# A change to a kernel

A Trainium2 kernel in raw Bass. Each change is traced through the code before it is run; then its result is given, and at the end why.

## The inputs

From the reference program:

~~~python
D_MODEL = 1024
BATCH = 1
SEQ = 1024
DEPTH = 1
D_MIX = D_MODEL
HEAD_DIM = 64
D_HYENA = D_MIX // 2
D_FOURIER = D_MIX - D_HYENA
N_HYENA_HEADS = D_HYENA // HEAD_DIM
N_FOURIER_GROUPS = D_FOURIER // HEAD_DIM
N_MIX_HEADS = N_HYENA_HEADS + N_FOURIER_GROUPS
D_IN_PROJ = 3 * D_HYENA + D_FOURIER
SHORT_CONV = 3
FILTER_EMB = 33
FILTER_BANDS = (FILTER_EMB - 1) // 2
FILTER_ORDER = 64
N_INNER_MLPS = 2
DECAY_FAST_PCT = 0.3
DECAY_SLOW_PCT = 1.5
DECAY_TARGET = 1e-2
N_GROUPS = 4
EXPERTS_PER_GROUP = 8
N_EXPERTS = N_GROUPS * EXPERTS_PER_GROUP
TOP_K = 2
D_EXPERT = D_MODEL // 2
MOE_BLOCK = 128
EPS = 1e-6
CHUNK = 64
BAND_CHUNKS = 9
ATTN_HEADS = 8
ATTN_WIDTH = ATTN_HEADS * HEAD_DIM
POOL_WINDOWS = (2, 4, 8, 16)
POOL_GROUPS = len(POOL_WINDOWS)
POOL_WIDTH = D_MODEL // 2
POOL_GROUP_DIM = POOL_WIDTH // POOL_GROUPS
MAX_REL_DIST = 256
N_REL = 2 * MAX_REL_DIST + 1
D_FF = 2816
CONV_WIDTH = 3
N_BRANCH = 2
_drawn_inputs = setup_inputs
def setup_inputs(seed=0):
    out = dict(first_inputs(seed))
    for name, value in second_inputs(seed + 1).items():
        if name != "x":
            out[name + "_2"] = value
    return out
def setup_inputs(seed=0):
    import zlib
    import numpy as np
    out = dict(_drawn_inputs(seed))
    spreads = {}
    factors = {'f_b_in': 3.695,
     'f_freq': 3.945,
     'b_group': 5.377,
     'b_router': 4.203,
     'b_gate_2': 8.0,
     'rel_bias_2': 6.346,
     'conv_b_2': 6.838}
    for name, (base, spread) in spreads.items():
        noise = np.random.default_rng([zlib.crc32(name.encode()), seed]).standard_normal(out[name].shape)
        drawn = base * np.exp(spread * noise) if base else spread * noise
        out[name] = jnp.asarray(drawn.astype(out[name].dtype))
    for name, factor in factors.items():
        out[name] = (out[name] * factor).astype(out[name].dtype)
    return out
~~~

## The kernel

This version passes the check below. Parts that the changes do not touch are left out, as marked.

~~~python
from contextlib import ExitStack, contextmanager
import numpy as np
import concourse.bass as bass
from concourse import mybir
ALU = mybir.AluOpType
ACT = mybir.ActivationFunctionType
AX_X = mybir.AxisListType.X
F32 = mybir.dt.float32
I32 = mybir.dt.int32
F32R = mybir.dt.float32r
P = 128
SEQ = 1024
D = 1024
TT = SEQ // P
KT = D // P
BANK = 512
# ... lines 17 to 25 left out
JT = HALF // P
TWO_PI = 2.0 * np.pi
QUART = HALF // 2
GROUPS = 4
PER_GROUP = 8
# ... lines 31 to 38 left out
UNIT = 2 * D
OWN_SLOTS = 9
RAW_SLOTS = OWN_SLOTS + TT * D // UNIT
SPLIT_SLOTS = 4
# ... lines 43 to 49 left out
ORDER = tuple(b % GROUPS * PER_GROUP + b // GROUPS for b in range(EXPERTS))
UNITS = _units()
N_UNITS = len(UNITS)
UNIT_AT = {unit: n for n, unit in enumerate(UNITS)}
def in_at(b, i):
# ... lines 55 to 60 stand in the diff
BAND = 9 * CHUNK
KEYS = BAND + CHUNK
KEY_TILES = KEYS // P
REL = 256
EXT = P + KEYS - 1
WINDOWS = (2, 4, 8, 16)
D_FF = 2816
FT = D_FF // P
# ... lines 69 to 76 left out
for _name, _n in (("norm1_g", KT), ("conv_w", 3 * 3 * HT), ("conv_b", 3 * HT), ("f_bias", HT), ("mix_g", KT),
                  ("norm_mix_pre_2", KT), ("b_gate_2", 2 * KT), ("pool_scale_2", HT), ("norm_ffn_pre_2", KT),
                  ("conv_w_2", 3 * 2 * FT), ("conv_b_2", 2 * FT), ("f_b", 3), ("f_freq", 3)):
# ... lines 80 to 88 left out
        self.sem = sem
# ... lines 90 to 101 left out
    for _ in range(n):
        nc.tensor.matmul(out, m.ident[:], m.ones[:], start=True, stop=True)
class SplitRing:
    def __init__(self, nc, m, mem, name, slots, shape, raw, raw_in=None, first_raw=None, parts=None):
        self.nc = nc
        self.raw = raw
        self.first_raw = first_raw or raw
        self.high_part, self.rest_part = parts or [mem.enter_context(nc.sbuf_tensor(f"{name}_{part}", [P, slots] + shape, F32R))
                                                   for part in ("high", "rest")]
        self.raw_in = raw_in or [m.sem(f"{name}_raw_in{s}") for s in range(slots)]
        self.high_done = [m.sem(f"{name}_high_done{s}") for s in range(slots)]
        self.rest_done = [m.sem(f"{name}_rest_done{s}") for s in range(slots)]
# ... lines 114 to 116 left out
    def load(self, engine, s, use, source, first=False):
        if not first:
            engine.wait_ge(self.rest_done[s], use)
        engine.dma_start(self.place(s, use), source).then_inc(self.raw_in[s], 16)
    def high(self, act, s, use, first=False):
        act.wait_ge(self.raw_in[s], (use + 1) * 16)
        if not first:
            act.wait_ge(self.used[s], use)
        self.nc.scalar.activation(self.high_part[:, s], self.place(s, use), ACT.Copy).then_inc(self.high_done[s], 1)
    def rest(self, dve, s, use):
        dve.wait_ge(self.high_done[s], use + 1)
        self.nc.vector.tensor_tensor(self.rest_part[:, s], self.place(s, use), self.high_part[:, s].bitcast(F32), ALU.subtract) \
            .then_inc(self.rest_done[s], 1)
    def arrived(self, pe, s, use):
        pe.wait_ge(self.rest_done[s], use + 1)
    def parts(self, s, *at):
        return self.high_part[(slice(None), s) + at], self.rest_part[(slice(None), s) + at]
class WideProduct:
# ... lines 135 to 137 left out
        self.nc, self.xT, self.weight, self.raw, self.ps = nc, xT, weight, raw, ps
# ... lines 139 to 149 left out
    def weight_high(self, act, k):
        act.wait_ge(self.raw_in[k], 16)
        self.nc.scalar.activation(self.w[0][:, k, :], self.raw[k], ACT.Copy).then_inc(self.w_high, 1)
# ... lines 153 to 212 left out
def project_first(nc, m, A, hT, filt):
    with ExitStack() as mem:
        sem = m.sem
        S = 2
# ... lines 217 to 222 left out
        ps = mem.enter_context(nc.psum_tensor("proj_ps", [P, PAIRS, 2, BANK], F32))
# ... lines 224 to 233 left out
        sums, rms, rstd = (mem.enter_context(nc.sbuf_tensor(f"norm1_{part}", [P, TT], F32)) for part in ("sums", "rms", "rstd"))
# ... lines 235 to 239 left out
        scaled_done = sem("norm1_scaled_done")
        turned = sem("norm1_turned")
        full_done = sem("norm1_full_done")
        high_done = sem("norm1_high_done")
        out_done = sem("norm1_out_done")
        block = mem.enter_context(nc.Block())
# ... lines 246 to 283 left out
        def _(pe):
# ... lines 285 to 324 left out
            for t in range(TT):
                pe.wait_ge(scaled_done, t + 1)
# ... lines 327 to 351 left out
        def _(act):
            def leave(t):
                act.wait_ge(full_done, t + 1)
                nc.scalar.activation(hT[0][:, :, t * P:(t + 1) * P], full[:, t % 2, :, :], ACT.Copy).then_inc(high_done, 1)
            act.wait_ge(m.eps_set, 1)
            for t in range(TT):
# ... lines 358 to 360 left out
                nc.scalar.activation(squares, x[:, t, :], ACT.Square, accum_out=sums[:, t:t + 1]).then_inc(summed, 1)
# ... lines 362 to 392 left out
        def _(pool):
# ... lines 394 to 399 left out
            for t in range(TT):
                pool.wait_ge(high_done, t + 1)
# ... lines 402 to 411 left out
        def _(dve):
# ... lines 413 to 452 left out
            for t in range(TT):
# ... lines 454 to 458 left out
                nc.vector.tensor_scalar(scaled[:, t % 2, :], x[:, t, :], rstd[:, t:t + 1], None, ALU.mult).then_inc(scaled_done, 1)
# ... lines 460 to 499 left out
def transform_mixes(nc, m, A, filt):
    with ExitStack() as mem:
        def sb(name, shape, dt=F32):
            return mem.enter_context(nc.sbuf_tensor(name, shape, dt))
        sem = m.sem
        SLOTS = 4
# ... lines 506 to 514 left out
        ps = mem.enter_context(nc.psum_tensor("mix_ps", [P, 8, BANK], F32))
        flat = m.res[:].rearrange("p t d -> p (t d)")
# ... lines 517 to 562 left out
        normed = sem("head_normed0")
# ... lines 564 to 568 left out
        block = mem.enter_context(nc.Block())
# ... lines 570 to 588 left out
        def _(sp):
            for n in range(N_TILES):
                if n >= SLOTS:
                    sp.wait_ge(tab_used, n - SLOTS + 1)
                sp.dma_start(place(n), table_tile(n)).then_inc(tab_in[n % SLOTS], 16)
                if n >= BACK + 12:
                    if n == BACK + 12:
                        sp.wait_ge(v_done, 2)
                        sp.dma_start(head_rows, A["head_spread"]).then_inc(head_rows_in, 16)
                    load_w_out(sp, n - (BACK + 12))
                if n == 1:
                    sp.dma_start(pick[:], A["head_pick"]).then_inc(pick_in, 16)
                    sp.dma_start(pair[:], A["pair_table"].rearrange("p t c -> p (t c)")).then_inc(pair_in, 16)
            for k in range(N_TILES - (BACK + 12), KT):
                load_w_out(sp, k)
        @block.tensor
        def _(pe):
# ... lines 606 to 628 left out
            def odd(trig):
                data = lag_dif if trig else lag_sum
                for mirror in range(2):
                    turn = trig ^ mirror
                    pe.wait_ge(filt.tab_in[2 * turn + 1], 32)
                    for a in range(2):
                        for phase in range(2):
                            given = lag_neg[:, trig, a, :] if mirror and phase else data[:, JT + 2 * phase + a, :]
# ... lines 637 to 807 left out
        def _(pool):
            given = m.mixT[:, HT:2 * HT, :]
            pool.wait_ge(U_done, 1)
            nc.gpsimd.tensor_copy(folded[:, 0, :, 0, 0:1], given[:, :, 0:1])
            nc.gpsimd.memset(folded[:, 1, :, 0, 0:1], 0.0)
            for trig, op in enumerate((ALU.add, ALU.subtract)):
                last = nc.gpsimd.tensor_tensor(folded[:, trig, :, 0, 1:QUART], given[:, :, 2:HALF:2],
                                               given[:, :, SEQ - 2:HALF:-2], op)
            last.then_inc(fold_done, 1)
            for trig, op in enumerate((ALU.add, ALU.subtract)):
                last = nc.gpsimd.tensor_tensor(folded[:, trig, :, 1, :], given[:, :, 1:HALF:2],
                                               given[:, :, SEQ - 1:HALF:-2], op)
            last.then_inc(fold_done, 1)
        @block.vector
        def _(dve):
# ... lines 823 to 879 left out
            given = m.mixT[:, HT:2 * HT, :]
# ... lines 881 to 904 left out
def head_norm_route(nc, m, A):
    with ExitStack() as mem:
        def sb(name, shape, dt=F32):
            return mem.enter_context(nc.sbuf_tensor(name, shape, dt))
        sem = m.sem
# ... lines 910 to 917 left out
        sums = sb("norm2_sums", [P, TT])
        rms = sb("norm2_rms", [P, TT])
        norm_rstd = sb("norm2_rstd", [P, TT])
        raw = m.K[:].rearrange("p a b f c -> p (a b f c)").rearrange("p (n c) -> p n c", c=SEQ)
# ... lines 922 to 939 left out
        normed = sem("head_normed")
# ... lines 941 to 945 left out
        added = sem("w_out_added")
# ... lines 947 to 949 left out
        scaled_done = sem("norm2_scaled_done")
        turned = sem("norm2_turned")
        hT_done = sem("norm2_hT_done")
# ... lines 953 to 959 left out
        block = mem.enter_context(nc.Block())
# ... lines 961 to 982 left out
        def _(pool):
            nc.gpsimd.memset(router.w[:], 0.0).then_inc(router.blank, 1)
            pool.wait_ge(router.loaded, 112)
            pool.wait_ge(g_col_in, 16)
            nc.gpsimd.tensor_tensor(router.w[:, :, 0:NL], router.w[:, :, 0:NL],
                                    g_col[:].unsqueeze(2).to_broadcast([P, KT, NL]), ALU.mult).then_inc(router_scaled, 1)
        @block.tensor
        def _(pe):
# ... lines 991 to 1034 left out
            def logits_across(t):
# ... lines 1036 to 1041 left out
                H = P // 2
# ... lines 1043 to 1068 left out
        def _(act):
# ... lines 1070 to 1077 left out
            def norm(t):
# ... lines 1079 to 1115 left out
        def _(dve):
# ... lines 1117 to 1132 left out
            def add(t):
                dve.wait_ge(tile_done, t + 1)
                nc.vector.tensor_tensor(m.res[:, t, :].rearrange("p (h c) -> p h c", h=2),
                                        m.res[:, t, :].rearrange("p (h c) -> p h c", h=2),
                                        ps_w[:, t % 2, :, :], ALU.add).then_inc(added, 1)
# ... lines 1138 to 1141 left out
            def norm(t):
# ... lines 1143 to 1192 left out
def first_mixer(nc, m, A):
# ... lines 1194 to 1196 left out
    with nc.sbuf_tensor("K", [P, 2, 2, JT, BANK], F32) as m.K:
        with nc.sbuf_tensor("mixT", [P, KT, SEQ], F32) as m.mixT:
# ... lines 1199 to 1203 left out
            with nc.sbuf_tensor("zT", [P, HT, SEQ], F32) as m.zT:
                with nc.sbuf_tensor("hT1_high", [P, KT, SEQ], F32R) as high, \
                        nc.sbuf_tensor("hT1_rest", [P, KT, SEQ], F32R) as rest, ExitStack() as mem:
# ... lines 1207 to 1215 left out
        self.before = sb("before", [P, P])
# ... lines 1217 to 1224 left out
        self.loaded = m.sem("router_in")
# ... lines 1226 to 1239 left out
        self.up = A["w_up"][0].rearrange("e (p k) n -> e p (k n)", p=P)
# ... lines 1241 to 1246 left out
class ExpertWeights(ExpertSources):
# ... lines 1248 to 1254 left out
        self.raw = [m.early_raw[:, s, :] for s in range(len(self.FIRST))] + [own[:, s, :] for s in order] + [lent[:, s, :] for s in range(RAW_SLOTS - OWN_SLOTS)]
        self.raw_in = m.expert_raw_in
        self.high_done = m.sem("expert_high_done")
        self.rest_done = m.sem("expert_rest_done")
        self.used = m.sem("expert_unit_used")
    def add_parts(self, nc, mem):
        self.high_part = mem.enter_context(nc.sbuf_tensor("expert_high", [P, SPLIT_SLOTS, UNIT], F32R))
        self.rest_part = mem.enter_context(nc.sbuf_tensor("expert_rest", [P, SPLIT_SLOTS, UNIT], F32R))
# ... lines 1263 to 1270 left out
    def high(self, act, n):
        act.wait_ge(self.raw_in[n % RAW_SLOTS], 16 * (n // RAW_SLOTS + 1))
        if n >= SPLIT_SLOTS:
            act.wait_ge(self.used, n - SPLIT_SLOTS + 1)
        self.nc.scalar.activation(self.high_part[:, n % SPLIT_SLOTS, :], self.raw[n % RAW_SLOTS], ACT.Copy) \
            .then_inc(self.high_done, 1)
# ... lines 1277 to 1289 left out
class Rows:
    SLOTS = 3
    def __init__(self, nc, m, mem):
        self.nc, self.m = nc, m
        self.data = mem.enter_context(nc.sbuf_tensor("rows", [CAP, self.SLOTS, D], F32))
# ... lines 1295 to 1299 left out
def route(nc, m, A, router, weights, rows):
    with ExitStack() as mem:
        def sb(name, shape, dt=F32):
            return mem.enter_context(nc.sbuf_tensor(name, shape, dt))
        sem = m.sem
        before, idx, limits, ps = router.before, router.idx, router.limits, router.ps
# ... lines 1306 to 1320 left out
        placed_w = nc.alloc_sbuf_tensor_at("placed_weights", [P, 2, TT, listed_blocks], F32,
                                           offset=nc.sbuf_base + -nc.sbuf_base % 32)
# ... lines 1323 to 1361 left out
        block = mem.enter_context(nc.Block())
        @block.sync
        def _(sp):
            for s in range(2):
                sp.wait_ge(m.norm2_stored[s], 16 * TT // 2)
            sp.wait_ge(m.mixed_residual_stored, 16 * TT)
            for n in range(len(weights.FIRST), RAW_SLOTS):
                weights.load(sp, n)
# ... lines 1370 to 1390 left out
        def _(pool):
            nc.gpsimd.memset(paired[:, :, 0:1], 0.0)
            nc.gpsimd.memset(going_on[:, :, 0:1], 0.0)
            nc.gpsimd.memset(going_on[:, :, 1:TT + 1], 1.0).then_inc(scan_ready, 1)
            nc.gpsimd.memset(rows.data[:], 0.0).then_inc(rows.blank, 1)
            pool.wait_ge(rows.blank, 1)
            for s in range(2):
                pool.wait_ge(m.norm2_stored[s], 16 * TT // 2)
            pool.wait_ge(ids_done, 1)
            rows.take(pool, 0, m.row_ids[:, ORDER[0]:ORDER[0] + 1])
            pool.sem_inc(gather_begun, 1)
        @block.scalar
        def _(act):
            act.wait_ge(gdiff_done, 1)
            nc.scalar.activation(gexp[:], gdiff[:], ACT.Exp).then_inc(gexp_done, 1)
            act.wait_ge(diff_done, 1)
            nc.scalar.activation(ratio[:], diff[:], ACT.Exp).then_inc(ratio_done, 1)
            for n in range(SPLIT_SLOTS - 1):
                weights.high(act, n)
# ... lines 1410 to 1516 left out
        sem = m.sem
        S = 2
# ... lines 1519 to 1551 left out
        block = mem.enter_context(nc.Block())
# ... lines 1553 to 1871 left out
def project_second(nc, m, A, hT):
    with ExitStack() as mem:
        sem = m.sem
        S = 4
# ... lines 1876 to 1878 left out
        ring.raw = [m.res[:, s, :].rearrange("p (k c) -> p k c", k=KT) for s in range(2)] + [own_raw[:, s] for s in range(2)]
# ... lines 1880 to 1889 left out
        normed = sem("final_normed")
        scaled_done = sem("norm3_scaled_done")
        turned = sem("norm3_turned")
        high_done = sem("norm3_high_done")
        out_done = sem("norm3_out_done")
        kept = [sem(f"residual_kept{t}") for t in range(2)]
        others_kept = sem("residual_others_kept")
        PAD = max(WINDOWS)
        LONG = PAD + SEQ
        place = m.res[:].rearrange("p t d -> p (t d)")
        u = place[:, 2 * D:2 * D + 2 * LONG].rearrange("p (n c) -> p n c", n=2)
        sums = place[:, 5 * D:5 * D + 2 * LONG].rearrange("p (n c) -> p n c", n=2)
# ... lines 1902 to 1906 left out
        ps = mem.enter_context(nc.psum_tensor("qkvu_ps", [P, 4, 2, BANK], F32))
# ... lines 1908 to 1913 left out
        block = mem.enter_context(nc.Block())
# ... lines 1915 to 2102 left out
        def _(dve):
# ... lines 2104 to 2107 left out
            def final_norm(t):
# ... lines 2109 to 2111 left out
                nc.vector.scalar_tensor_tensor(out=m.res[:, t, :], in0=m.res[:, t, :], scalar=rstd[0][:, t:t + 1],
                                               in1=final_row, op0=ALU.mult, op1=ALU.mult).then_inc(normed, 1)
            def next_norm(t):
# ... lines 2115 to 2117 left out
                nc.vector.scalar_tensor_tensor(out=scaled[:, t % 2, :], in0=m.res[:, t, :], scalar=rstd[1][:, t:t + 1],
                                               in1=gamma_row, op0=ALU.mult, op1=ALU.mult).then_inc(scaled_done, 1)
            def leave(t):
                dve.wait_ge(high_done, t + 1)
# ... lines 2122 to 2160 left out
def band_attention(nc, m, A):
    with ExitStack() as mem:
        def sb(name, shape, dt=F32):
            return mem.enter_context(nc.sbuf_tensor(name, shape, dt))
        sem = m.sem
# ... lines 2166 to 2190 left out
        block = mem.enter_context(nc.Block())
# ... lines 2192 to 2194 left out
        def _(sp):
            for s in range(2):
                at = (4 * ATT // P + s * KT) * P
                sp.dma_start(m.gates_raw[s], A["w_in_2"][0].rearrange("(k p) n -> p k n", p=P)[:, :, at:at + P]) \
                    .then_inc(m.gates_in[s], 16)
# ... lines 2200 to 2254 left out
        def _(act):
# ... lines 2256 to 2260 left out
            def leave(n, b):
# ... lines 2262 to 2265 left out
                nc.scalar.activation(probT[:, n % 2, tiles, :].rearrange("p j q -> p (j q)"),
                                     ps_p[:, tiles.start * P:tiles.stop * P], ACT.Copy).then_inc(probT_done, 1)
# ... lines 2268 to 2276 left out
        def _(pool):
            for n in range(N):
                pool.wait_ge(inv_done, n + 1)
                if n >= 2:
                    pool.wait_ge(pv_mm, n - 1)
                for h in range(2):
                    last = nc.gpsimd.tensor_scalar(spread[:, n % 2, h, :], m.ones[:, 0:HEAD], inv[:, n, h:h + 1], None, ALU.mult)
                last.then_inc(spread_done, 1)
# ... lines 2285 to 2312 left out
def gated_mix(nc, m, A, hT):
    with ExitStack() as mem:
        def sb(name, shape, dt=F32):
            return mem.enter_context(nc.sbuf_tensor(name, shape, dt))
        sem = m.sem
        S = 2
# ... lines 2319 to 2342 left out
        block = mem.enter_context(nc.Block())
# ... lines 2344 to 2347 left out
        def _(sp):
            def gate_load(s, d):
                ring.load(sp, s, d, w2[:, :, bass.ds((d + (first_gate + s * KT)) * P, P)])
            def branch_load(s, d, first=False):
                if not first:
                    sp.wait_ge(branch_mm[s], d)
                sp.dma_start(w_raw[:, s, :, :], outs[s][:, :, bass.ds(d * P, P)]).then_inc(w_in[s], 16)
            for s in range(S):
                branch_load(s, 0, first=True)
            with sp.Fori(1, KT) as d:
                for s in range(S):
                    gate_load(s, d)
                for s in range(S):
                    branch_load(s, d)
            for k in range(2):
                sp.wait_ge(ring.rest_done[k], KT)
                sp.dma_start(m.w_o_raw[k], A["w_o_2"][0, k * P:(k + 1) * P, :]).then_inc(m.w_o_in[k], 16)
# ... lines 2365 to 2425 left out
        def _(dve):
# ... lines 2427 to 2431 left out
            def mix(d, last=False):
                branch_weights(d)
                if not last:
                    for s in range(S):
                        ring.rest(dve, s, d + 1)
                row = m.mixT[:, bass.ds(d, 1), :].rearrange("p o (h c) -> p (o h) c", h=2)
                def halves(data):
                    return data.rearrange("p (h c) -> p h c", h=2)
                dve.wait_ge(branch_mm[0], d + 1)
                dve.wait_ge(gate_out[0], d + 1)
                nc.vector.tensor_tensor(row, halves(gate[0]), ps_y[:, 0, :, :], ALU.mult).then_inc(branch_out[0], 1)
                dve.wait_ge(branch_mm[1], d + 1)
                dve.wait_ge(gate_out[1], d + 1)
                nc.vector.tensor_tensor(halves(gate[1]), halves(gate[1]), ps_y[:, 1, :, :], ALU.mult).then_inc(gated, 1)
                dve.wait_ge(branch_out[0], d + 1)
                dve.wait_ge(gated, d + 1)
                nc.vector.tensor_tensor(row, row, halves(gate[1]), ALU.add).then_inc(branch_out[1], 1)
# ... lines 2449 to 2459 left out
class PostNorm:
    def __init__(self, nc, m, mem, name, res):
        def sb(part, shape):
            return mem.enter_context(nc.sbuf_tensor(f"{name}_{part}", shape, F32))
        self.res = res
        self.squares = sb("squares", [P, D])
        self.sums = sb("sums", [P, TT])
# ... lines 2467 to 2471 left out
        self.res_in = m.sem(f"{name}_res_in")
# ... lines 2473 to 2476 left out
        self.added = m.sem(f"{name}_added")
    def scalar_part(self, nc, act, m, t, ps):
        if t:
            act.wait_ge(self.squared, t)
        nc.scalar.activation(self.squares[:].rearrange("p (h c) -> p h c", h=2), ps, ACT.Square,
                             accum_out=self.sums[:, t:t + 1]).then_inc(self.squared, 1)
        act.wait_ge(self.squared, t + 1)
        nc.scalar.activation(self.rms[:, t:t + 1], self.sums[:, t:t + 1], ACT.Sqrt, bias=m.eps[:], scale=1.0 / D) \
            .then_inc(self.rms_done, 1)
    def vector_part(self, nc, dve, m, t, ps, res_in=None):
        if t == 0:
            dve.wait_ge(self.gamma_in, 16)
        if res_in is not None:
            dve.wait_ge(res_in, 16)
        elif t == 0:
            dve.wait_ge(self.res_in, 16)
        dve.wait_ge(self.rms_done, t + 1)
        nc.vector.reciprocal(self.rstd[:, t:t + 1], self.rms[:, t:t + 1]).then_inc(self.rstd_done, 1)
        dve.wait_ge(self.rstd_done, t + 1)
        nc.vector.scalar_tensor_tensor(out=self.scaled[:, t % 2, :].rearrange("p (h c) -> p h c", h=2), in0=ps,
                                       scalar=self.rstd[:, t:t + 1],
                                       in1=self.gamma[:].rearrange("p (h c) -> p h c", h=2),
                                       op0=ALU.mult, op1=ALU.mult).then_inc(self.left_psum, 1)
        dve.wait_ge(self.left_psum, t + 1)
        nc.vector.tensor_tensor(self.res[:, t, :], self.res[:, t, :], self.scaled[:, t % 2, :], ALU.add) \
            .then_inc(self.added, 1)
def mix_output(nc, m, A, raw, blocks, up):
    with ExitStack() as mem:
        sem = m.sem
        norm = PostNorm(nc, m, mem, "mix_post", m.res)
        ps = mem.enter_context(nc.psum_tensor("w_o_ps", [P, 2, 2, BANK], F32))
        ps_t = mem.enter_context(nc.psum_tensor("norm4_ps", [P, 2, KT, P], F32))
        wide = WideProduct(nc, m, mem, "w_o", m.mixT, A["w_o_2"][0], raw, m.w_o_in, ps)
        sums, rms, rstd = (mem.enter_context(nc.sbuf_tensor(f"norm4_{part}", [P, TT], F32)) for part in ("sums", "rms", "rstd"))
        scaled = mem.enter_context(nc.sbuf_tensor("norm4_scaled", [P, 2, D], F32))
        squared = sem("norm4_squared")
        rms_done = sem("norm4_rms_done")
        rstd_done = sem("norm4_rstd_done")
        scaled_done = sem("norm4_scaled_done")
# ... lines 2516 to 2522 stand in the diff
        def _(sp):
            wide.load(sp)
            sp.dma_start(norm.gamma[:], A["norm_mix_post_2"].to_broadcast([P, D])).then_inc(norm.gamma_in, 16)
            for t in range(TT):
                sp.wait_ge(wide.w_rest, t + 1)
# ... lines 2528 to 2540 stand in the diff
                pe.wait_ge(scaled_done, t + 1)
                if t >= 2:
                    pe.wait_ge(hT_done, t - 1)
                for k in range(KT):
                    last = nc.tensor.transpose(ps_t[:, t % 2, k, :], scaled[:, t % 2, k * P:(k + 1) * P], m.ident[:])
                last.then_inc(turned, 1)
            for t in range(TT):
                wide.tile_product(pe, t, norm.left_psum, t - 1, between=None if t == 0 else lambda: turn(t - 1))
            turn(TT - 1)
        @block.scalar
        def _(act):
            def second_norm(t):
                act.wait_ge(norm.added, t + 1)
                act.wait_ge(norm.squared, t + 1)
                nc.scalar.activation(norm.squares[:], m.res[:, t, :], ACT.Square, accum_out=sums[:, t:t + 1]) \
                    .then_inc(squared, 1)
                act.wait_ge(squared, t + 1)
                nc.scalar.activation(rms[:, t:t + 1], sums[:, t:t + 1], ACT.Sqrt, bias=m.eps[:], scale=1.0 / D) \
# ... lines 2559 to 2563 left out
            for t in range(TT):
                act.wait_ge(wide.done, t + 1)
                if t + 2 < TT:
                    wide.tile_high(act, t + 2)
                if t:
# ... lines 2569 to 2574 stand in the diff
            at, _ = COLS["norm_ffn_pre_2"]
            gamma = m.params[:, at:at + KT].unsqueeze(2).to_broadcast([P, KT, P])
            def normed(t):
                dve.wait_ge(rms_done, t + 1)
                nc.vector.reciprocal(rstd[:, t:t + 1], rms[:, t:t + 1]).then_inc(rstd_done, 1)
                dve.wait_ge(rstd_done, t + 1)
                if t >= 2:
                    dve.wait_ge(turned, t - 1)
                nc.vector.tensor_scalar(scaled[:, t % 2, :], m.res[:, t, :], rstd[:, t:t + 1], None, ALU.mult) \
                    .then_inc(scaled_done, 1)
            def turn_out(t):
                dve.wait_ge(turned, t + 1)
# ... lines 2587 to 2600 stand in the diff
                nc.vector.tensor_tensor(b12, b21, t2, ALU.subtract).then_inc(mixed, 1)
            wide.tile_rest(dve, 0)
            for k in range(KT):
                wide.weight_rest(dve, k)
            wide.tile_rest(dve, 1)
# ... lines 2606 to 2619 stand in the diff
        self.nc, self.m = nc, m
        H = KT // 2
        self.mixed_at = nc.sbuf_base + -nc.sbuf_base % 32
# ... lines 2623 to 2630 stand in the diff
        H = KT // 2
        if given in (self.T1, self.T2, self.T3):
            return mixed[:, (self.T1, self.T2, self.T3).index(given)]
        k, tokens = {self.B11: (0, 0), self.B21: (H, 0), self.T4: (0, BANK), self.B22: (H, BANK)}[given]
        return plain[:, k:k + H, tokens:tokens + BANK]
    def raw(self, given):
# ... lines 2637 to 2656 stand in the diff
            for h in range(2):
                sp.dma_start(self.raw[:, f % 2, s, h], self.source[:, h, :, at:at + P]).then_inc(self.loaded[f % 2], 16)
def ffn_up(nc, m, A, blocks, up, pieces):
    with ExitStack() as mem:
        def sb(name, shape, dt=F32):
            return mem.enter_context(nc.sbuf_tensor(name, shape, dt))
        sem = m.sem
        H = KT // 2
        SLOTS = 10
        AHEAD = 8
# ... lines 2667 to 2673 stand in the diff
        m.ffn_value = nc.alloc_sbuf_tensor_at("ffn_value", [P, 2, SEQ], F32, offset=nc.sbuf_base + -nc.sbuf_base % 32)
        sb("ffn_value_room", [P, 2, SEQ])
        m.ffn_gate = nc.alloc_sbuf_tensor_at("ffn_gate", [P, SEQ], F32, offset=nc.sbuf_base + -nc.sbuf_base % 32)
        sb("ffn_gate_room", [P, SEQ])
# ... lines 2678 to 2684 stand in the diff
        first_kept = sem("up_first_kept")
        joined = sem("up_joined")
        value_centre, gate_centre = sem("ffn_value_centre"), sem("ffn_gate_centre")
        value_near, gate_near = sem("ffn_value_near_tap"), sem("ffn_gate_near_tap")
# ... lines 2689 to 2692 left out
        block = mem.enter_context(nc.Block())
        taps_at, bias_at = COLS["conv_w_2"][0], COLS["conv_b_2"][0]
        NAMES = ("P1", "P2", "P6", "P5", "P7", "P4", "P3")
        JOINS = ("value_early", "two", "value_part", "three", "gate_late", "gate_early", "value_late")
        PLAN = [(f, name) for f in range(FT) for name in NAMES]
        AT = {job: n for n, job in enumerate(PLAN)}
        GIVEN = {"P1": TokenBlocks.B11, "P2": TokenBlocks.B21, "P3": TokenBlocks.B22, "P4": TokenBlocks.T4,
                 "P5": TokenBlocks.T1, "P6": TokenBlocks.T2, "P7": TokenBlocks.T3}
        SUM_OF = {"P5": 0, "P6": 1, "P7": 2, "P3": 3}
        def operand(n):
            f, name = PLAN[n]
            if name in SUM_OF:
                return sums[:, SUM_OF[name]]
            s, h = {"P1": (0, 0), "P2": (0, 1), "P4": (1, 1)}[name]
            return raw[:, f % 2, s, h]
        def bank(f, name):
            return ps[:, AT[f, name] % 8, :]
        def joined_to(engine, f, name):
            engine.wait_ge(joined, len(JOINS) * f + JOINS.index(name) + 1)
        READ_BY = {"P2": "value_early", "P6": "two", "P5": "gate_late", "P7": "three", "P4": "gate_early", "P3": "value_late"}
        @block.sync
        def _(sp):
            def load(f):
                sp.wait_ge(rest_done, AT[f - 2, "P4"] + 1)
                sp.wait_ge(sums_done, 4 * (f - 1))
                up.load(sp, f)
            for f in range(FT):
                if f + 2 < FT:
# ... lines 2721 to 2724 left out
                if f == FT - 1:
                    sp.wait_ge(rest_done, len(PLAN))
                    sp.wait_ge(sums_done, 4 * FT)
                    for i in range(2):
                        sp.wait_ge(stored[i], 16 * (FT // 2 - 1))
                    for n in range(pieces.SLOTS):
                        pieces.load(sp, n)
            for i in range(2):
# ... lines 2733 to 2755 stand in the diff
                pe.wait_ge(rest_done, n + 1)
                if n >= 8:
                    f_then, name_then = PLAN[n - 8]
                    if name_then == "P1":
                        pe.wait_ge(first_kept, f_then + 1)
                    else:
                        joined_to(pe, f_then, READ_BY[name_then])
                s, given = n % SLOTS, GIVEN[name]
                if f == 0:
                    pe.wait_ge(blocks.rest_done, given + 1)
                for k in range(H):
                    last = product(nc, bank(f, name), (op_high[:, s, k, :], op_rest[:, s, k, :]),
                                   blocks.parts(given, k),
                                   start=(k == 0), stop=(k == H - 1))
                last.then_inc(used, 1)
        @block.scalar
        def _(act):
            def high(n):
                if n >= len(PLAN):
                    return
                f, name = PLAN[n]
                if name in SUM_OF:
                    act.wait_ge(sums_done, 4 * f + SUM_OF[name] + 1)
                else:
                    act.wait_ge(w_in[f % 2], 64 * (f // 2 + 1))
                if n >= SLOTS:
                    act.wait_ge(used, n - SLOTS + 1)
                nc.scalar.activation(op_high[:, n % SLOTS], operand(n), ACT.Copy).then_inc(high_done, 1)
            def centre(f, s, into, given, centred):
                nc.scalar.activation(into, given, ACT.Identity,
                                     bias=m.params[:, bias_at + s * FT + f:bias_at + s * FT + f + 1],
                                     scale=m.params[:, taps_at + (4 + s) * FT + f:taps_at + (4 + s) * FT + f + 1]) \
                    .then_inc(centred, 1)
            def finish(f):
                joined_to(act, f, "value_late")
                if f >= 2:
                    act.wait_ge(stored[f % 2], 16 * (f // 2))
                centre(f, 0, value[:, f % 2, :], value_raw, value_centre)
                act.wait_ge(gate_far, f + 1)
# ... lines 2795 to 2801 stand in the diff
                if name == "P1":
                    if f:
                        finish(f - 1)
                        joined_to(act, f - 1, "two")
                    act.wait_ge(used, n + 1)
                    nc.scalar.activation(first_part[:], bank(f, name), ACT.Copy).then_inc(first_kept, 1)
                if name == "P3":
# ... lines 2809 to 2813 left out
        def _(dve):
            def rest(f, name):
                n = AT[f, name] + AHEAD
                if n < len(PLAN):
                    rest_of(n)
            def rest_of(n):
                dve.wait_ge(high_done, n + 1)
                nc.vector.tensor_tensor(op_rest[:, n % SLOTS], operand(n), op_high[:, n % SLOTS].bitcast(F32), ALU.subtract) \
                    .then_inc(rest_done, 1)
            def join(f, name, into, part):
                dve.wait_ge(used, AT[f, name] + 1)
                nc.vector.tensor_tensor(into, part, bank(f, name), ALU.add).then_inc(joined, 1)
            def taps(f, s, into, given, centred, near, far):
                dve.wait_ge(centred, f + 1)
                for back, out in ((1, near), (2, far)):
                    if back == 2:
                        dve.wait_ge(near, f + 1)
                    at = taps_at + (2 * (2 - back) + s) * FT + f
                    nc.vector.scalar_tensor_tensor(out=into[:, back:SEQ], in0=given[:, 0:SEQ - back],
# ... lines 2833 to 2838 left out
            for n in range(AHEAD):
                rest_of(n)
                if n < len(TokenBlocks.ORDER):
                    blocks.rest(dve, n)
# ... lines 2843 to 2870 left out
class DownPieces:
    SLOTS = 3
# ... lines 2873 to 2882 left out
def ffn_down(nc, m, A, pieces):
    with ExitStack() as mem:
        sem = m.sem
        S = pieces.SLOTS
        QUAD = 4
        N = 2 * FT
        res = mem.enter_context(nc.sbuf_tensor("final_res", [P, TT, D], F32))
# ... lines 2890 to 2893 left out
        norm = PostNorm(nc, m, mem, "ffn_post", res)
        ps = mem.enter_context(nc.psum_tensor("down_ps", [P, QUAD, 2, BANK], F32))
# ... lines 2896 to 2907 left out
        block = mem.enter_context(nc.Block())
        @block.sync
        def _(sp):
            for n in range(S, N):
                sp.wait_ge(x_rest_done, n - S + 1)
                sp.wait_ge(ring.rest_done[n % S], n // S)
                if n == FT - 1:
                    sp.wait_ge(last_stored, 16)
                pieces.load(sp, n)
                if n == 2 * S:
                    sp.wait_ge(last_prod, 1)
                    sp.dma_start(m.prod_dram[FT - 1], value).then_inc(last_stored, 16)
                if n == S:
                    sp.dma_start(norm.gamma[:], A["norm_ffn_post_2"].to_broadcast([P, D])).then_inc(norm.gamma_in, 16)
                    sp.dma_start(res[:], m.res_dram.rearrange("(t p) d -> p t d", p=P)).then_inc(norm.res_in, 16)
            for t in range(TT):
                sp.wait_ge(norm.added, t + 1)
                sp.dma_start(A["out"][0, t * P:(t + 1) * P, :], res[:, t, :]).then_inc(stored, 16)
            sp.wait_ge(stored, 16 * TT)
        @block.tensor
        def _(pe):
# ... lines 2929 to 2931 left out
            def products(n, q):
                turn, f, s = n // FT, n % FT, n % S
                if turn and f == 0:
                    pe.wait_ge(norm.left_psum, q + 1)
# ... lines 2936 to 2962 left out
        def _(act):
# ... lines 2964 to 2966 left out
            for n in range(N):
                if n == S:
                    f = FT - 1
                    nc.scalar.activation(value, value_raw, ACT.Identity, bias=m.params[:, bias_at + f:bias_at + f + 1],
                                         scale=m.params[:, taps_at + 4 * FT + f:taps_at + 4 * FT + f + 1]).then_inc(last_centre, 1)
# ... lines 2972 to 2978 left out
                nc.scalar.activation(x_high[:, n % S, :], x_raw[n % S], ACT.Copy).then_inc(x_high_done, 1)
# ... lines 2980 to 3011 left out
def second_block(nc, m, A, section):
    m.res_dram = nc.dram_tensor("residual", (SEQ, D), F32).ap()
    m.prod_dram = nc.dram_tensor("gated_products", (FT, P, SEQ), F32).ap()
    m.bias_rows = nc.dram_tensor("bias_rows", (HEADS, P, EXT), F32).ap()
    with ExitStack() as mem:
        mem.enter_context(nc.sbuf_tensor("mixT2_room", [P, KT, SEQ], F32))
        m.mixT = m.mixT2
        with ExitStack() as mem2:
# ... lines 3020 to 3028 left out
            with nc.sbuf_tensor("v", [P, TT, ATT], F32) as m.v:
                m.ring_high_at = nc.sbuf_base + -nc.sbuf_base % 32
                with nc.sbuf_tensor("qkvu_w_room", [P, 4, KT, P], F32):
# ... lines 3032 to 3040 left out
        blocks, up = TokenBlocks(nc, m, mem), UpWeights(nc, m, A)
# ... lines 3042 to 3074 left out
        self.sem = nc.alloc_semaphore
# ... lines 3076 to 3082 left out
        self.res = sb("res", [P, TT, D])
# ... lines 3084 to 3097 left out
        def sem(name):
            made.append(nc.alloc_semaphore(name))
            return made[-1]
        self.sem = sem
        yield
        self.sem = whole
# ... lines 3104 to 3132 left out
    before = np.triu(np.ones((P, P)), 1)
# ... lines 3134 to 3176 left out
~~~

## The check

Each version is built for the chip and then run in the instruction-level simulator with its race detector on. The run must end, and the outputs must be finite and agree with the reference within bounds. A version can fail by a data race, a semaphore race, a deadlock, NaN or inf, wrong values, a read of memory that it has not written, or a refusal by the build. The simulator fills memory that was never written with NaN and refuses most reads of bytes that still belong to an earlier tile.

## Change 1, to the kernel above

~~~diff
--- before.py
+++ after.py
@@ -55,6 +55,7 @@
     return UNIT_AT[b, i]
 def out_at(b, i):
     return UNIT_AT[b, 4 + i]
+FIRST_BLOCK_AT = 215 * 1024
 HEADS = 8
 ATT = HEADS * HEAD
 CHUNK = 64
@@ -2516,7 +2517,7 @@
         turned = sem("norm4_turned")
         hT_done = sem("norm4_hT_done")
         mixed = sem("norm4_mixed")
-        kept = [sem(f"res_kept{late}") for late in range(2)]
+        kept = [sem(f"res_kept{part}") for part in range(3)]
         res_tile_in = [sem(f"mix_res_in{t}") for t in range(TT)]
         block = mem.enter_context(nc.Block())
         @block.sync
@@ -2528,13 +2529,21 @@
                 sp.dma_start(m.res[:, t, :], m.res_dram[t * P:(t + 1) * P, :]).then_inc(res_tile_in[t], 16)
             for t in range(TT):
                 sp.wait_ge(norm.added, t + 1)
-                sp.dma_start(m.res_dram[t * P:(t + 1) * P, :], m.res[:, t, :]).then_inc(kept[t // (TT // 2)], 16)
+                sp.dma_start(m.res_dram[t * P:(t + 1) * P, :], m.res[:, t, :]).then_inc(kept[max(t // 2 - 1, 0)], 16)
                 if t == TT // 2:
                     sp.wait_ge(kept[0], 16 * TT // 2)
                     sp.wait_ge(scaled_done, TT // 2)
                     for f in range(2):
                         up.load(sp, f)
-            sp.wait_ge(kept[1], 16 * TT // 2)
+            for part in (1, 2):
+                sp.wait_ge(kept[part], 32)
+        @block.gpsimd
+        def _(pool):
+            pool.wait_ge(up.loaded[0], 64)
+            pool.wait_ge(kept[1], 32)
+            pool.wait_ge(scaled_done, 6)
+            pool.wait_ge(norm.added, TT - 1)
+            up.add(pool, 0)
         @block.tensor
         def _(pe):
             def turn(t):
@@ -2569,6 +2578,9 @@
                     act.wait_ge(squared, t)
                 norm.scalar_part(nc, act, m, t, ps[:, t % 2, :, :])
                 second_norm(t)
+                if t == TT // 2 + 1:
+                    act.wait_ge(hT_done, TT // 2)
+                    blocks.high(act, TokenBlocks.B11)
         @block.vector
         def _(dve):
             H = KT // 2
@@ -2587,14 +2599,17 @@
                 dve.wait_ge(wide.x_rest, t + 1)
                 nc.vector.tensor_tensor(m.mixT[:, :, t * P:(t + 1) * P], ps_t[:, t % 2, :, :], gamma, ALU.mult) \
                     .then_inc(hT_done, 1)
-            def mix(i):
+            def mixed_tiles(i):
                 early, late = slice(i * P, (i + 1) * P), slice(BANK + i * P, BANK + (i + 1) * P)
-                b11, b21 = m.mixT[:, 0:H, early], m.mixT[:, H:KT, early]
-                b12, b22 = m.mixT[:, 0:H, late], m.mixT[:, H:KT, late]
-                t1, t2, t3 = (blocks.mixed_raw[:, n, :, early] for n in range(3))
+                return (m.mixT[:, 0:H, early], m.mixT[:, H:KT, early], m.mixT[:, 0:H, late], m.mixT[:, H:KT, late],
+                        *(blocks.mixed_raw[:, n, :, early] for n in range(3)))
+            def mix_early(i):
+                b11, b21, b12, b22, t1, t2, t3 = mixed_tiles(i)
                 dve.wait_ge(hT_done, TT // 2 + i + 1)
                 nc.vector.tensor_tensor(t1, b12, b11, ALU.subtract).then_inc(mixed, 1)
                 nc.vector.tensor_tensor(t3, b22, b12, ALU.subtract).then_inc(mixed, 1)
+            def mix_late(i):
+                b11, b21, b12, b22, t1, t2, t3 = mixed_tiles(i)
                 dve.wait_ge(mixed, 4 * i + 1)
                 nc.vector.tensor_tensor(t2, b22, t1, ALU.subtract).then_inc(mixed, 1)
                 dve.wait_ge(mixed, 4 * i + 3)
@@ -2606,14 +2621,17 @@
             for t in range(TT):
                 if t + 2 < TT:
                     wide.tile_rest(dve, t + 2)
-                norm.vector_part(nc, dve, m, t, ps[:, t % 2, :, :], res_in=res_tile_in[t])
-                normed(t)
                 if t:
                     turn_out(t - 1)
                 if t > TT // 2:
-                    mix(t - 1 - TT // 2)
+                    mix_early(t - 1 - TT // 2)
+                norm.vector_part(nc, dve, m, t, ps[:, t % 2, :, :], res_in=res_tile_in[t])
+                if t > TT // 2:
+                    mix_late(t - 1 - TT // 2)
+                normed(t)
             turn_out(TT - 1)
-            mix(TT // 2 - 1)
+            mix_early(TT // 2 - 1)
+            mix_late(TT // 2 - 1)
 class TokenBlocks:
     ORDER = B11, B21, T2, T1, T3, T4, B22 = range(7)
     def __init__(self, nc, m, mem):
@@ -2623,8 +2641,9 @@
         self.mixed_raw = mem.enter_context(nc.sbuf_tensor("mixed_blocks", [P, 3, H, BANK], F32))
         self.high_done = m.sem("blocks_high_done")
         self.rest_done = m.sem("blocks_rest_done")
+        self.first_high = nc.alloc_sbuf_tensor_at("first_block_high", [P, KT // 2, BANK], F32R, offset=FIRST_BLOCK_AT)
     def add_parts(self, nc, mem):
-        self.high_part = mem.enter_context(nc.sbuf_tensor("blocks_high", [P, 7, KT // 2, BANK], F32R))
+        self.high_part = mem.enter_context(nc.sbuf_tensor("blocks_high", [P, 6, KT // 2, BANK], F32R))
         self.plain_rest = nc.alloc_sbuf_tensor_at("plain_blocks_rest", [P, KT, SEQ], F32R, offset=self.m.mix_at)
         self.mixed_rest = nc.alloc_sbuf_tensor_at("mixed_blocks_rest", [P, 3, KT // 2, BANK], F32R, offset=self.mixed_at)
     def place(self, given, plain, mixed):
@@ -2637,20 +2656,37 @@
         return self.place(given, self.m.mixT, self.mixed_raw)
     def rest_part(self, given):
         return self.place(given, self.plain_rest, self.mixed_rest)
+    def high_of(self, given):
+        return self.high_part[:, given - 1] if given else self.first_high[:]
     def high(self, act, given):
-        self.nc.scalar.activation(self.high_part[:, given], self.raw(given), ACT.Copy).then_inc(self.high_done, 1)
+        self.nc.scalar.activation(self.high_of(given), self.raw(given), ACT.Copy).then_inc(self.high_done, 1)
     def rest(self, dve, given):
         dve.wait_ge(self.high_done, given + 1)
-        self.nc.vector.tensor_tensor(self.rest_part(given), self.raw(given), self.high_part[:, given].bitcast(F32),
+        self.nc.vector.tensor_tensor(self.rest_part(given), self.raw(given), self.high_of(given).bitcast(F32),
                                      ALU.subtract).then_inc(self.rest_done, 1)
     def parts(self, given, k):
-        return self.high_part[:, given, k, :], self.rest_part(given)[:, k, :]
+        return self.high_of(given)[:, k, :], self.rest_part(given)[:, k, :]
 class UpWeights:
     def __init__(self, nc, m, A):
+        self.nc = nc
+        self.sums = m.res[:].rearrange("p t d -> p (t d)")[:, 4 * D:6 * D].rearrange("p (n k c) -> p n k c", n=4, k=KT // 2)
+        self.sums_done = m.sem("up_sums_done")
         self.raw = m.res[:].rearrange("p t d -> p (t d)")[:, 0:4 * D] \
             .rearrange("p (u s h k c) -> p u s h k c", u=2, s=2, h=2, k=KT // 2)
         self.loaded = [m.sem(f"up_w_in{u}") for u in range(2)]
         self.source = A["w_up_2"][0].rearrange("(h k p) n -> p h k n", p=P, k=KT // 2)
+    def add(self, pool, f, rest_done=None, AT=None):
+        (a11, a12), (a21, a22) = [[self.raw[:, f % 2, s, h] for h in range(2)] for s in range(2)]
+        self.nc.gpsimd.tensor_tensor(self.sums[:, 0], a21, a22, ALU.add).then_inc(self.sums_done, 1)
+        pool.wait_ge(self.sums_done, 4 * f + 1)
+        self.nc.gpsimd.tensor_tensor(self.sums[:, 1], self.sums[:, 0], a11, ALU.subtract).then_inc(self.sums_done, 1)
+        if f:
+            pool.wait_ge(rest_done, AT[f - 1, "P7"] + 1)
+        self.nc.gpsimd.tensor_tensor(self.sums[:, 2], a11, a21, ALU.subtract).then_inc(self.sums_done, 1)
+        pool.wait_ge(self.sums_done, 4 * f + 2)
+        if f:
+            pool.wait_ge(rest_done, AT[f - 1, "P3"] + 1)
+        self.nc.gpsimd.tensor_tensor(self.sums[:, 3], a12, self.sums[:, 1], ALU.subtract).then_inc(self.sums_done, 1)
     def load(self, sp, f):
         for s in range(2):
             at = s * D_FF + f * P
@@ -2667,7 +2703,7 @@
         flat = m.res[:].rearrange("p t d -> p (t d)")
         raw, w_in = up.raw, up.loaded
         blocks.add_parts(nc, mem)
-        sums = flat[:, 4 * D:6 * D].rearrange("p (n k c) -> p n k c", n=4, k=H)
+        sums, sums_done = up.sums, up.sums_done
         value_raw, gate_raw = m.res[:, 6, :], m.res[:, 7, :]
         op_high = sb("up_operand_high", [P, SLOTS, H, P], F32R)
         op_rest = sb("up_operand_rest", [P, SLOTS, H, P], F32R)
@@ -2678,7 +2714,6 @@
         value, gate = m.ffn_value, m.ffn_gate
         first_part, two_parts, three_parts = (sb(f"up_part{i}", [P, BANK]) for i in range(3))
         ps = mem.enter_context(nc.psum_tensor("up_ps", [P, 8, BANK], F32))
-        sums_done = sem("up_sums_done")
         high_done = sem("up_operand_high_done")
         rest_done = sem("up_operand_rest_done")
         used = sem("up_operand_used")
@@ -2733,23 +2768,11 @@
                 sp.wait_ge(stored[i], 16 * (FT // 2 - i))
         @block.gpsimd
         def _(pool):
-            pool.wait_ge(blocks.rest_done, 1)
-            for f in range(FT):
-                (a11, a12), (a21, a22) = [[raw[:, f % 2, s, h] for h in range(2)] for s in range(2)]
+            for f in range(1, FT):
                 pool.wait_ge(w_in[f % 2], 64 * (f // 2 + 1))
-                if f:
-                    pool.wait_ge(sums_done, 4 * f)
-                    pool.wait_ge(rest_done, AT[f - 1, "P5"] + 1)
-                nc.gpsimd.tensor_tensor(sums[:, 0], a21, a22, ALU.add).then_inc(sums_done, 1)
-                pool.wait_ge(sums_done, 4 * f + 1)
-                nc.gpsimd.tensor_tensor(sums[:, 1], sums[:, 0], a11, ALU.subtract).then_inc(sums_done, 1)
-                if f:
-                    pool.wait_ge(rest_done, AT[f - 1, "P7"] + 1)
-                nc.gpsimd.tensor_tensor(sums[:, 2], a11, a21, ALU.subtract).then_inc(sums_done, 1)
-                pool.wait_ge(sums_done, 4 * f + 2)
-                if f:
-                    pool.wait_ge(rest_done, AT[f - 1, "P3"] + 1)
-                nc.gpsimd.tensor_tensor(sums[:, 3], a12, sums[:, 1], ALU.subtract).then_inc(sums_done, 1)
+                pool.wait_ge(sums_done, 4 * f)
+                pool.wait_ge(rest_done, AT[f - 1, "P5"] + 1)
+                up.add(pool, f, rest_done, AT)
         @block.tensor
         def _(pe):
             for n, (f, name) in enumerate(PLAN):
@@ -2795,7 +2818,7 @@
                 nc.scalar.activation(gate[:], gate[:], ACT.Gelu_apprx_tanh).then_inc(gelu, 1)
             for n in range(AHEAD):
                 high(n)
-                if n < len(TokenBlocks.ORDER):
+                if 0 < n < len(TokenBlocks.ORDER):
                     blocks.high(act, n)
             for n, (f, name) in enumerate(PLAN):
                 high(n + AHEAD)
~~~

### Trace

1. The diff in order.
   - `FIRST_BLOCK_AT = 215 * 1024` is a new byte offset.
   - `kept` grows from two semaphores to three, indexed by `max(t // 2 - 1, 0)`, and the SP tail waits on parts 1 and 2.
   - `mix_output` gains a GpSimd block that calls `up.add(pool, 0)`.
   - ACT gains `blocks.high(act, TokenBlocks.B11)` at t=5.
   - `mix` becomes `mix_early` and `mix_late`, and the DVE loop is reordered.
   - `TokenBlocks` gets `first_high` at the fixed offset; `blocks_high` shrinks from 7 to 6 slots; `high_of` maps between them.
   - `UpWeights` takes over `sums`, `sums_done` and `add`.
   - `ffn_up` uses these, its Pool loop starts at f=1, and ACT skips block 0.

2. `kept` counts. The index for t=0..7 is 0,0,0,0,1,1,2,2. Part 0 receives four DMAs, 64 in all, and SP at t=4 waits for `16 * TT // 2` = 64. Parts 1 and 2 receive 32 each, matching the waits of 32. The Trainium skill page on DMA warns that only the full count shows that data landed, because engines finish separately; every wait here is the full sum of its semaphore. No later DMA can fill an earlier count.

3. Does the early `add` overwrite live residual tiles? `self.sums` is flat `4 * D:6 * D`, which is res tiles 4 and 5; its shape 4x4x128 = 2048 floats fits.
   - Readers of those tiles: the stores of t=4,5, closed by `pool.wait_ge(kept[1], 32)`.
   - `normed(4)` and `normed(5)`, closed by `pool.wait_ge(scaled_done, 6)`.
   - `second_norm(4)` and `(5)` on ACT read them for Square; `normed(t)` waits for `rms_done`, which ACT raises after its own wait on `squared`, so `scaled_done` 6 covers them.
   - The DVE adds into the tiles precede `norm.added` 6, and the Pool waits for 7.

4. What does the Pool read? `raw[:, 0]` is flat 0 to 2047, tiles 0 and 1. `up.load(sp, 0)` issues 2x2 DMAs of 16, so `up.loaded[0]` reaches 64, the value awaited. That load starts after `kept[0]` 64 and `scaled_done` 4. The operands are all SBUF fp32, legal on GpSimd. Dependent sums are separated by `sums_done` 1 and 2, which matches the warning that consecutive Pool instructions alone are no barrier between cores.

5. The second half of `sums`. For f=0 the removed `pool.wait_ge(blocks.rest_done, 1)` guarded no printed reader of tiles 4 and 5 beyond those of step 3. In `ffn_up`, ACT waits for `4 * f + SUM_OF[name] + 1`, so at f=0 it finds 1 to 4 from the earlier block. At f=1 the Pool waits `w_in[1]` 64, `sums_done` 4, `rest_done` for (0, P5), then (0, P7), then (0, P3), as the old loop did. P6 precedes P5 in NAMES, so P5's wait covers sum 1 too. At f=21 the wait is 84 and the sequence ends at 88 = `4 * FT`, which SP awaits. SP's load(2) waits `rest_done` for (0, P4) and `sums_done` 4, so raw slot 0 is safe. `up.sums_done` is made beside `up.loaded`, whose counts already cross the two phases.

6. B11 on ACT. `place` gives B11 as k 0..3, tokens 0..511 of `mixT`. Tokens 0..511 are written by `turn_out(0..3)`, so hT_done 4 is exact. Does anything write B11 afterwards in `mix_output`? `mix_late` writes only `b12`, tokens from BANK on, and T1..T3 go to `mixed_raw`. Later `turn_out`s write tiles 4..7. The in-place write by `blocks.rest(dve, 0)` waits `high_done` 1, so it follows the Copy. Can ACT block? At its t=5, `second_norm(5)` has already needed `vector_part(5)`, behind `turn_out(3)` from trip 4; no cycle.

7. Indices after the split. `high_of(0)` is [P,4,512]; for given 1..6 it uses slots 0..5 of six. ACT in `ffn_up` runs n=1..6, so `high_done` goes 1 then 2..7, and `rest` waits given+1. Every raw, rest and PE path goes through `high_of`. No block is read before its write.

8. The DVE reorder, by trips. At t=1: `tile_rest(3)`, `turn_out(0)`, `vector_part(1)`, `normed(1)`. `turn_out(0)` needs turned 1; PE's turn(0) lies between parts of product 1 and needs scaled_done 1, already given by `normed(0)`. At t=5: `turn_out(4)` needs turn(4) in product 5, which needs scaled_done 5, hT_done 3 and left_psum 4, all from earlier trips. At t=7: `turn_out(6)` needs turn(6) in product 7, requiring left_psum 6 from `vector_part(5)` and hT_done 5. `vector_part(t)` needs ACT's `scalar_part(t)`, which does not wait on the moved turn_out. No loop of waits arises.

9. Could the split mix lose an order? At t=5, `mix_early(0)` waits hT_done 5, raised by the `turn_out(4)` just issued. It raises mixed to 2; `mix_late(0)` waits 1 and 3 and ends at 4. t3 reads b12 before b12 is overwritten, closed by the wait on 3. Next, `mix_early(1)` waits hT_done 6. The last calls use i=3 and hT_done 8 after `turn_out(7)`. PSUM: `ps` fills four banks and `ps_t` another four, and the turned/hT_done waits are unchanged.

10. Does `first_high` share bytes with another tensor? It spans 220160 to 228352, inside 229376. The Trainium skill gives 224 KiB active and a 16 KiB descriptor reserve, without an offset for that reserve.
   - `ffn_up` printed KiB: res 32, mixT 32, mixed blocks 24, highs 48, operands 40, value and gate 12, parts 6; sum 194, against 202 before, besides constants and base.
   - `mix_output`: res 32, mixT 32, mixed 24, PostNorm 16, norm4 scaled 8, plus `WideProduct`, whose allocations are left out.
   - The reload of res tile t after `w_rest` t+1 fits raw weights borrowing `m.res`, so no further 32 KiB need be added for them.
   A 16 KiB base reserve would end the `ffn_up` stack near 210 KiB plus constants, below 215. The full total cannot be formed; no printed line shows an overlap.

11. Weighing. Counts, reuse and wait order all close. The riskiest new access is the Pool's write over res tiles 4 and 5, closed by `kept[1]` 32 with `scaled_done` 6. The remaining doubt is the fixed offset, which could meet hidden allocations or the build's limit. A pass is forecast.

Verdict before the run: it passes the check (chance of passing: 76 in 100).

### Result

The version passed the check.

## Why change 1 passed

A near version failed with a data race:

~~~text
RaceCondition: Single-core race (core 0)
WRITE(res) without proper synchronization with prior op READ(res) which is Activation instruction #811, but this WRITE is only synchronized with Activation instructions through #809.
Prior Instruction I-16767 : ACT Activation wait:S[up_sums_done]>=1 out=[dt.float32r@up_operand_high_set+1536:[[5120, 128], [1, 512]]] in=[dt.float32@res_set+4096:[[8192, 128], [1, 512]], 0, 1, 0] func=ActivationFunctionType.Copy  update:S[up_operand_high_done]++1
[cut]
~~~

From that version to this one:

~~~diff
--- before.py
+++ after.py
@@ -2772,5 +2772,5 @@
                 pool.wait_ge(w_in[f % 2], 64 * (f // 2 + 1))
                 pool.wait_ge(sums_done, 4 * f)
-                pool.wait_ge(rest_done, AT[f - 1, "P6"] + 1)
+                pool.wait_ge(rest_done, AT[f - 1, "P5"] + 1)
                 up.add(pool, f, rest_done, AT)
         @block.tensor
~~~

The easiest place to break is the second use of the single `sums` buffer. `SUM_OF` gives P5 index 0, and `up.add(pool, 1, rest_done, AT)` begins by overwriting `self.sums[:, 0]`. The line that keeps this right is `pool.wait_ge(rest_done, AT[f - 1, "P5"] + 1)`. In `NAMES` P5 is fourth, so at f=1 the wait is for 4. `rest_of(3)` gives the fourth `rest_done` after reading the operand, and it first waits for `high_done` 4. So both the ACT read and the DVE read of sum 0 are finished.

The near version waits on P6, which is third: `rest_done` 3. That covers the reads up to P6's only. The message's read at `res_set+4096` is 4 * D, sum 0; its output at 1536 is slot 3 of 512 floats, P5 of f=0. ACT is synchronized only through #809, likely `high(2)`, with `blocks.high` between it and #811. The printed part of the message does not name the writer; likely it is the Pool's first write for f=1. DVE's read in `rest_of(3)` is likewise uncovered, by the code.

The rule, from the code and the message: a refill by a compute instruction, like the Pool's here, must be ordered after the last reader of the slot it overwrites. The near version on a chip: not run.

The trace in hindsight. The forecast was right. Step 5 decided it: it lists the P5 wait at f=1 and notes that P6 comes earlier, so 4 covers sums 0 and 1. It did not spell out that P5 is the reader of sum 0. One sentence of step 7 is too wide: `high`, `rest` and `parts` go through `high_of`, but `raw` and `rest_part` go through `place`; the slot indices it counted are right. Step 11 ranked the early write over res tiles 4 and 5 highest, while the near run's fault was in the refill of sum 0. Step 8's placing of `turn` inside a product, and step 10's space total and position of the reserve, rested on left-out lines or a guess. The pass settles only the outcome for the build and the simulator, not the total itself: no refusal, deadlock or overlap was reported with `first_high` at 220160. Where a chip keeps the reserve is not run.

To carry over. When a change moves or splits a loop that refills a shared buffer, match each overwrite to the reader of that very slot, and check that the wait's count includes that reader's position in the job order.
